# A change to a kernel

A Trainium2 kernel in raw Bass for eight cores. Each change is traced through the code before it is run; then its result is given, and at the end why.

## The inputs

From the reference program:

~~~python
D_MODEL = 1024
BATCH = 8
SEQ = 2048
DEPTH = 1
DEC_BATCH = 128
DEC_SEQ = 4
CONV_DIM = D_MODEL
CONV_WIDTH = 31
SSM_EXPAND = 2
SSM_DIM = SSM_EXPAND * D_MODEL
SSM_HEAD_DIM = 64
SSM_HEADS = SSM_DIM // SSM_HEAD_DIM
SSM_GROUPS = 8
SSM_STATE = 128
SSM_CONV_WIDTH = 4
SSM_CHUNK = 128
SSM_XBC = SSM_DIM + 2 * SSM_GROUPS * SSM_STATE
IN_SIZES = (CONV_DIM, CONV_DIM, CONV_DIM, SSM_DIM, SSM_XBC, SSM_HEADS, D_MODEL, D_MODEL)
IN_PROJ_DIM = 3 * CONV_DIM + SSM_DIM + SSM_XBC + SSM_HEADS + 2 * D_MODEL
EPS = 1e-6
def setup_inputs(seed: int = 0) -> dict:
    key = jax.random.key(seed)
    ks = jax.random.split(key, 26)
    f32 = jnp.float32
    def nrm(k, shape, s):
        return jax.random.normal(k, shape, f32) * s
    dt0 = jnp.exp(jax.random.uniform(ks[19], (DEPTH, SSM_HEADS), f32,
                                     minval=math.log(1e-3), maxval=math.log(1e-1)))
    return {
        'x_prompt': nrm(ks[0], (BATCH, SEQ, D_MODEL), 1.0),
        'x_sample': nrm(ks[1], (DEC_BATCH, DEC_SEQ, D_MODEL), 1.0),
        'c_prompt': nrm(ks[2], (BATCH, D_MODEL), 1.0),
        'c_sample': nrm(ks[3], (DEC_BATCH, D_MODEL), 1.0),
        'state_conf_conv': nrm(ks[4], (DEPTH, DEC_BATCH, CONV_WIDTH - 1, CONV_DIM), 1.0),
        'state_ssm_conv': nrm(ks[5], (DEPTH, DEC_BATCH, SSM_CONV_WIDTH - 1, SSM_XBC), 1.0),
        'state_ssm': nrm(ks[6], (DEPTH, DEC_BATCH, SSM_HEADS, SSM_HEAD_DIM, SSM_STATE), 0.1),
        'w_ada': nrm(ks[7], (DEPTH, D_MODEL, 3 * D_MODEL), 0.1 * D_MODEL ** -0.5),
        'b_ada': nrm(ks[8], (DEPTH, 3 * D_MODEL), 0.01),
        'g_pre': 1.0 + nrm(ks[9], (DEPTH, D_MODEL), 0.01),
        'g_post': 1.0 + nrm(ks[10], (DEPTH, D_MODEL), 0.01),
        'w_in': nrm(ks[11], (DEPTH, D_MODEL, IN_PROJ_DIM), D_MODEL ** -0.5),
        'conf_dw_w': nrm(ks[12], (DEPTH, CONV_WIDTH, CONV_DIM), CONV_WIDTH ** -0.5),
        'conf_dw_b': nrm(ks[13], (DEPTH, CONV_DIM), 0.01),
        'conf_ln_g': 1.0 + nrm(ks[14], (DEPTH, CONV_DIM), 0.01),
        'conf_ln_b': nrm(ks[15], (DEPTH, CONV_DIM), 0.01),
        'w_conf_out': nrm(ks[16], (DEPTH, CONV_DIM, D_MODEL), CONV_DIM ** -0.5),
        'ssm_dw_w': nrm(ks[17], (DEPTH, SSM_CONV_WIDTH, SSM_XBC), SSM_CONV_WIDTH ** -0.5),
        'ssm_dw_b': nrm(ks[18], (DEPTH, SSM_XBC), 0.01),
        'ssm_dt_bias': dt0 + jnp.log(-jnp.expm1(-dt0)),
        'ssm_a_log': jnp.log(jax.random.uniform(ks[20], (DEPTH, SSM_HEADS), f32, minval=1.0, maxval=16.0)),
        'ssm_d': 1.0 + nrm(ks[21], (DEPTH, SSM_HEADS), 0.01),
        'ssm_norm_g': 1.0 + nrm(ks[22], (DEPTH, SSM_DIM), 0.01),
        'w_ssm_out': nrm(ks[23], (DEPTH, SSM_DIM, D_MODEL), SSM_DIM ** -0.5),
        'w_o': nrm(ks[24], (DEPTH, D_MODEL, D_MODEL), D_MODEL ** -0.5),
    }
~~~

## The kernel

This version passes the check below. Parts that the changes do not touch are left out, as marked.

~~~python
import contextlib
import numpy as np
import concourse.bass as bass
import concourse.mybir as mybir
from concourse.bass_utils import run_bass_kernel_spmd
F32 = mybir.dt.float32
BF16 = mybir.dt.bfloat16
AF = mybir.ActivationFunctionType
ALU = mybir.AluOpType
D = 1024
NCORE = 8
SEQ = 2048
# ... lines 13 to 17 left out
PC_SDW, PC_GPRE, PC_GPOST, PC_BADA, PC_LNG, PC_LNB, PC_SDWB, PC_NG = (0, 128, 136, 144, 168, 176, 184, 216)
K_ID, K_TRI, K_SUT, K_PRM, K_DTB, K_A, K_D, K_CT, K_BD, K_SAME, K_SEQ, K_N = (
    0, 128, 256, 384, 616, 648, 680, 696, 832, 896, 960, 976)
class Tally:
    def __init__(self, sem, step, known):
        self.sem, self.step, self.known, self.n, self.at = sem, step, known, 0, {}
    def up(self, *key):
        self.n += self.step
        self.at[key] = self.n
        return self.sem, self.step
# ... lines 28 to 34 left out
    def total(self):
        if self.known is None:
            return self.sem, 1
        return self.sem, max(self.known.values())
def v3(ap, a):
    return ap.rearrange("p (a b) -> p a b", a=a)
# ... lines 41 to 52 left out
def build_pass(known):
# ... lines 54 to 56 left out
    def tally(name, step=1):
        t = Tally(stack.enter_context(nc.semaphore(name)), step, None if known is None else known[name])
        tallies[name] = t
        return t
    def ring(name, n):
        return [tally("%s%d" % (name, i), 16) for i in range(n)]
    def din(name, shape):
        return nc.dram_tensor(name, list(shape), F32, kind="ExternalInput").ap()
    def dout(name, shape):
        return nc.dram_tensor(name, list(shape), F32, kind="ExternalOutput").ap()
    xp = din("xp", [SEQ, D])
    xs_in = din("xs", [64, D])
    kf = din("kf", [128, K_N])
    kb = din("kb", [128, 1408])
    w_dt = din("w_dt", [128, 8, 32])
    w_ada = din("w_ada", [12, 128, 8, 256])
    ka = din("ka", [128, 384])
    w_vg = din("w_vg", [2, 128, 8192])
    w_gt = din("w_gt", [8, 128, 1024])
    w_tc = din("w_tc", [8, 128, 2048])
    w_wg = din("w_wg", [8, 128, 6144])
    w_c1 = din("w_c1", [8, 128, 2048])
    w_c2 = din("w_c2", [8, 128, 3072])
    w_wo = din("w_wo", [2, 128, 4096])
    st_conf = din("st_conf", [16, 30, D])
    st_cs = din("st_cs", [2, 4, 32, 18, 128])
    st_xT = din("st_xT", [8, 128, 192])
    st_h = din("st_h", [16, 2048, 128])
    st_hT = din("st_hT", [8, 4, 128, 1024])
# ... lines 86 to 90 left out
    o_xtail = dout("o_xtail", [128, 96])
    o_xraw = dout("o_xraw", [8, 128, 256])
# ... lines 93 to 98 stand in the diff
        for d_ in shape[1:]:
            n *= d_
        off = (place[0] + 31) // 32 * 32
        place[0] = off + n * (4 if dtype == F32 else 2)
        assert place[0] <= 229344, (name, place[0])
        return nc.alloc_sbuf_tensor_at(name, list(shape), dtype, offset=off)[:]
    ps = [stack.enter_context(nc.psum_tensor("ps%d" % i, [128, 512], F32))[:] for i in range(8)]
    def psb(i):
        return ps[i].bitcast(BF16)
    r0 = [16512]
# ... lines 109 to 115 stand in the diff
    modT = sb("modT", [128, 24, 17], F32, r0)
    G_all = sb("G_all", [128, 8, 17], F32, r0)
    wdt = sb("wdt", [128, 8, 32], BF16, r0)
    epsb = sb("epsb", [128, 1], F32, r0)
    ssx = sb("ssx", [128, 3, 4], F32, r0)
    ssd = sb("ssd", [128, 4, 5], F32, r0)
    dts = sb("dts", [64, 6, 32], F32, r0)
    xtail = sb("xtail", [128, 8, 4, 3], F32, r0)
    yns0 = (r0[0] + 31) // 32 * 32
    yn_s = sb("yn_s", [128, 16, 64], BF16, r0)
# ... lines 126 to 132 left out
    x0 = r0[0]
# ... lines 134 to 138 left out
    dtv, ecv, cdv, dendv, ncum = (dt_all[:, i] for i in range(5))
# ... lines 140 to 145 left out
    cvb, quads = v3(KA[:, 0:256], 2), KA[:, 256:384]
    mst = sb("mst", [128, 3, 82], F32, pa)
    pa1 = [x0]
    wa = [sb("wa%d" % i, [128, 8, 256], F32, pa1) for i in range(3)]
    xt = [sb("xt%d" % i, [128, 1024], F32, pa1) for i in range(4)]
    assert pa1[0] <= x0 + 82 * 512
    pa1 = [x0 + 82 * 512]
    wv1 = sb("wv1", [128, 8192], BF16, pa1)
# ... lines 154 to 165 stand in the diff
    wgt = [sb("wgt%d" % i, [128, 1024], BF16, [RB0 + 2048 * i]) for i in range(6)]
    U5 = [sb("U5%d" % i, [128, 8, 83], BF16, [RB0 + 12288 + 1344 * i]) for i in range(2)]
# ... lines 168 to 171 left out
    assert pa2[0] <= ex0 + 8192
    wv = (wv0, wv1)
    pb = [x0]
# ... lines 175 to 177 left out
    Dg = sb("Dg", [128, 4, 4, 128], BF16, pb)
    xdt = [sb("xdt%d" % i, [128, 4, 256], BF16, pb) for i in range(2)]
# ... lines 180 to 186 stand in the diff
    HTbf = [sb("HTbf%d" % i, [128, 256], BF16, pb) for i in range(2)]
    Hd = sb("Hd", [128, 256], F32, pb)
# ... lines 189 to 232 left out
    pe_done, act_done, dve_done, pool_done = tally("pe_done"), tally("act_done"), tally("dve_done"), tally("pool_done")
    kf_in, kb_in, hist_in = tally("kf_in", 16), tally("kb_in", 16), tally("hist_in", 16)
    wada_in, x_in, w_in_ = ring("wada_in", 3), ring("x_in", 4), ring("w_in", 2)
# ... lines 236 to 245 stand in the diff
        return (i + 1) % 2 if kind == "wg" else i % 2
    def wtile(kind, i):
        return rb[slot(kind, i)][:, 0:COLS[kind]]
    def w_ready(kind, i):
        return w_in_[slot(kind, i)][kind, i]
# ... lines 251 to 257 stand in the diff
    ORDER += [("gt", j) for j in range(15, 25)] + [("stat", 0)] + [("gt", j) for j in range(25, 30)]
    for j in range(34):
        ORDER += [("ln", j)] + ([("gt", 30 + j)] if j < 10 else [])
    def ends(z):
        h, a = divmod(8 * z, 128)
# ... lines 263 to 267 left out
    def rows(i):
# ... lines 269 to 317 left out
    with nc.Block() as block:
        @block.tensor
        def _(e):
# ... lines 321 to 355 left out
            def vg(n):
# ... lines 357 to 360 left out
                if n in (0, 17):
                    e.wait_ge(*vg_in[h].total())
# ... lines 363 to 368 left out
                ins.then_inc(*pe_done.up("vg", n))
# ... lines 370 to 377 left out
            def cums():
                e.wait_ge(*dve_done["dtl"])
                e.wait_ge(*dve_done["modT", 1])
                for bank, w in ((ps[5], trib), (ps[7], onesb)):
                    e.matmul(bank, lhsT=w, rhs=dth.rearrange("p a b -> p (a b)"), start=True, stop=False)
# ... lines 383 to 388 stand in the diff
                e.wait_ge(*dve_done["ex", z])
                e.wait_ge(*act_done["ex", z])
                for j in range(8):
# ... lines 392 to 405 left out
                    elif j == 7:
                        ins.then_inc(*pe_done.up("tp", z))
# ... lines 408 to 443 left out
            for i in range(8):
                ada(i)
                if i == 3:
                    e.wait_ge(*kb_in.total())
            turn(0)
            pro(0)
            for k in range(4):
                pro(k + 1)
                for i in range(4 * k, 4 * k + 4):
                    vg(i)
                if k:
                    ada(7 + k)
            vg(16)
# ... lines 457 to 460 left out
            for kind, n in ORDER:
                if kind == "vg":
# ... lines 463 to 468 stand in the diff
                    gate(n)
                elif kind == "stat":
# ... lines 471 to 473 left out
            def item(k, u, j):
                g, s = divmod(u, 4)
                w = v3(wtile("wg", g), 8)
# ... lines 477 to 504 left out
            def xtok(u):
                e.wait_ge(*dve_done["cbm", u])
                for c in range(4):
                    for j in range(2):
# ... lines 509 to 524 stand in the diff
                if n:
                    e.wait_ge(*dve_done["ytok", n - 1])
                for h in range(4):
                    e.matmul(ps[7][:, h * 64:(h + 1) * 64], lhsT=MT[c % 2][:, h, :], rhs=xdt[u % 2][:, c, h * 64:(h + 1) * 64],
# ... lines 529 to 627 left out
            def merge(kind, dc, k):
                m = 5 * dc + k + (40 if kind == "c2" else 0)
                if k == 0:
                    e.wait_ge(*w_ready(kind, dc))
# ... lines 632 to 637 left out
                if kind == "c2" and dc == 0:
                    e.wait_ge(*(yn_in.total() if k < NB else dve_done["yn_s", 7]))
# ... lines 640 to 679 left out
        def _(e):
            e.wait_ge(*kf_in["kf"])
            e.activation(out=scT, in_=scT, func=AF.Silu).then_inc(*act_done.up("scT"))
            e.activation(out=a_bc, in_=a_bc, func=AF.Exp).then_inc(*act_done.up("a_bc"))
            e.wait_ge(*pool_done["ones"])
            def rms(k, np_):
                w = 4 if k < NB else 1
                e.wait_ge(*dve_done["ss", k])
                e.activation(out=ssx[0:np_, 1, 0:w], in_=ssx[0:np_, 0, 0:w], func=AF.Ln, bias=epsb[0:np_, :], scale=1.0 / D).then_inc(
                    *act_done.up("ln", k))
                e.wait_ge(*act_done["ln", k])
                e.activation(out=ssx[0:np_, 2, 0:w], in_=ssx[0:np_, 1, 0:w], func=AF.Exp, scale=-0.5).then_inc(*act_done.up("rs", k))
            def pro(k):
# ... lines 693 to 697 left out
                for q in range(4):
                    r = 4 * k + q
                    e.wait_ge(*pe_done["xt", k, q])
                    for kc in (2 * q, 2 * q + 1):
                        ins = e.activation(out=hT[:, kc, blk(k)], in_=psb(4 + r % 3)[:, (kc % 2) * 512:(kc % 2) * 512 + 512], func=AF.Identity,
                                           bias=modT[:, kc, 0:1], scale=G_all[:, kc, 0:1])
                    ins.then_inc(*act_done.up("hT", r))
            def glu(n):
                np_ = rows(tile(n)[1])[1]
                e.wait_ge(*pe_done["vg", n])
# ... lines 708 to 710 left out
            def spread(z):
                e.wait_ge(*tc_in[z // 4 % 2][z // 4])
                e.wait_ge(*pool_done["zero"])
                if z >= 2:
                    e.wait_ge(*pe_done["tp", z - 2])
# ... lines 716 to 737 left out
            def row(r):
                e.wait_ge(*pe_done["ada", 2 * r + 1])
                e.activation(out=modR[:, 512 * r:512 * r + 512], in_=ps[r if r < 4 else 7][0:17, :], func=AF.Copy).then_inc(*act_done.up("mr", r))
# ... lines 741 to 755 left out
            e.activation(out=dtn_s, in_=dtn_s, func=AF.Exp).then_inc(*act_done.up("dtx"))
            e.wait_ge(*act_done["dtx"])
            e.activation(out=dtv, in_=ncum, func=AF.Ln, bias=1.0)
            e.activation(out=dt_s, in_=dtn_s, func=AF.Ln, bias=1.0).then_inc(*act_done.up("dtl"))
            spread(0)
            for kind, n in ORDER:
                if kind == "vg":
                    glu(n)
                elif kind == "cq":
                    e.wait_ge(*pe_done["cq"])
                    e.activation(out=ecv, in_=v3(ps[5], 16), func=AF.Exp)
                    e.activation(out=cdv, in_=v3(ps[7], 16), func=AF.Exp)
                    e.activation(out=e_s, in_=ps[6][0:64, 32:64], func=AF.Exp).then_inc(*act_done.up("ec"))
# ... lines 769 to 774 stand in the diff
                elif kind == "gt":
                    gate(n)
                elif kind == "stat":
                    e.wait_ge(*dve_done["var"])
                    e.activation(out=mst[:, 1, :], in_=mst[:, 2, :], func=AF.Ln, bias=epsb).then_inc(*act_done.up("lnv"))
                    e.wait_ge(*act_done["lnv"])
                    e.activation(out=mst[:, 1, :], in_=mst[:, 1, :], func=AF.Exp, scale=-0.5).then_inc(*act_done.up("rstdv"))
# ... lines 782 to 784 left out
            def item(k, u, j):
# ... lines 786 to 788 left out
                if k == "p":
# ... lines 790 to 793 left out
                    e.activation(out=xpad[u % 2][:, j, 3:515], in_=bank, func=AF.Copy).then_inc(*act_done.up("ev", "p", u, j))
                elif k == "c":
                    if u >= 2 and j < 2:
                        e.wait_ge(*dve_done["t1", u - 2])
                    col = PC_SDWB + CH(g, j)
                    e.activation(out=xact[u % 2][:, j, :], in_=bank, func=AF.Silu, bias=prm[:, col:col + 1]).then_inc(
# ... lines 800 to 802 left out
                        e.wait_ge(*pool_done["yg", u - 2])
                    e.activation(out=zs[u % 2][:, j, :], in_=bank, func=AF.Silu).then_inc(*act_done.up("ev", "z", u, j))
# ... lines 805 to 817 stand in the diff
                    e.wait_ge(*pe_done["py", n - 2])
                if u % 4 == 0 and c == 0:
# ... lines 820 to 822 left out
                e.activation(out=HTbf[c % 2], in_=HT[u // 4 % 2], func=AF.Copy).then_inc(*act_done.up("HTb", n))
            def epi(u, part):
# ... lines 825 to 831 left out
                else:
# ... lines 833 to 835 left out
                    e.activation(out=rstd, in_=ps[pp_bank("pms", u, 0)], func=AF.Ln, bias=epsb, scale=1.0 / 256.0).then_inc(
                        *act_done.up("ev", "pms", u, 0))
                    e.wait_ge(*act_done["ev", "pms", u, 0])
                    e.activation(out=rstd, in_=rstd, func=AF.Exp, scale=-0.5).then_inc(*act_done.up("rstd", u))
            def step(g, k, i):
                if k == "f":
# ... lines 842 to 846 left out
                    e.activation(out=raw_s.rearrange("p a b -> p (a b)"), in_=ps[2][:, 0:256], func=AF.Copy).then_inc(*act_done.up("raw", g))
                    e.activation(out=zs_s.rearrange("p a b -> p (a b)"), in_=ps[2][:, 256:384], func=AF.Silu).then_inc(*act_done.up("zs_s", g))
                elif k == "c":
# ... lines 850 to 853 left out
                    for j in range(4):
                        col = PC_SDWB + CH(g, j)
                        ins = e.activation(out=xact_s[:, j, :], in_=ps[2][:, 64 * j:64 * j + 64], func=AF.Silu, bias=prm[:, col:col + 1])
                    ins.then_inc(*act_done.up("xact_s", g))
                elif k == "b2":
# ... lines 859 to 862 left out
                    e.activation(out=E_s.rearrange("p a b -> p (a b)"), in_=ps[2][0:64, 0:256], func=AF.Exp).then_inc(*act_done.up("E_s", g))
                    e.activation(out=cdc, in_=ps[2][:, 256:288], func=AF.Exp).then_inc(*act_done.up("cdc", g))
# ... lines 865 to 869 left out
                elif k == "ms":
# ... lines 871 to 873 left out
                    e.activation(out=rs_s, in_=ps[2][:, 0:64], func=AF.Ln, bias=epsb, scale=1.0 / 256.0).then_inc(*act_done.up("rsl", g))
                    e.wait_ge(*act_done["rsl", g])
                    e.activation(out=rs_s, in_=rs_s, func=AF.Exp, scale=-0.5).then_inc(*act_done.up("rs_s", g))
            for n in range(-1, 33):
                for s in range(8):
# ... lines 879 to 899 left out
                    if n + 1 < 32 and s == 5:
                        e.wait_ge(*pe_done["ptb", n + 1])
                        e.activation(out=Btok[(n + 1) % 2], in_=v3(psb(4)[:, 0:512], 4), func=AF.Copy).then_inc(*act_done.up("Btok", n + 1))
# ... lines 903 to 905 left out
            for m in range(80):
                if m == 45:
# ... lines 908 to 910 left out
                    for half in range(2):
                        e.wait_ge(*pe_done["gg", 2 + half])
                        e.activation(out=GGs[:, half * 512:half * 512 + 512], in_=ps[(7, 2)[half]][0:64, :], func=AF.Copy).then_inc(
# ... lines 914 to 921 left out
            for i in range(17):
# ... lines 923 to 934 left out
                e.activation(out=ssd[0:np_, i % 4, 3:4], in_=ssd[0:np_, i % 4, 2:3], func=AF.Ln, bias=epsb[0:np_, :], scale=1.0 / D).then_inc(
                    *act_done.up("oln", i))
                e.wait_ge(*act_done["oln", i])
                e.activation(out=ssd[0:np_, i % 4, 4:5], in_=ssd[0:np_, i % 4, 3:4], func=AF.Exp, scale=-0.5).then_inc(*act_done.up("ors", i))
        @block.vector
        def _(e):
# ... lines 941 to 943 left out
            e.wait_ge(*kb_in.total())
            def pro(k):
# ... lines 946 to 958 left out
                else:
# ... lines 960 to 966 left out
                    e.tensor_tensor(out=g4(st4), in0=psb(5)[:, 0:512].rearrange("p (a b c) -> p a b c", a=8, b=16),
                                    in1=G_all[:, :, 1:17].unsqueeze(3).broadcast_to([128, 8, 16, 4]), op=ALU.mult).then_inc(*dve_done.up("st4"))
                    e.wait_ge(*dve_done["st4"])
                    e.tensor_tensor(out=g4(hT[:, :, SEQ:NT]), in0=g4(st4), in1=modT[:, 0:8, 1:17].unsqueeze(3).broadcast_to([128, 8, 16, 4]),
                                    op=ALU.add).then_inc(*dve_done.up("hTs"))
# ... lines 972 to 985 left out
            def spread(z):
                e.wait_ge(*tc_in[z // 4 % 2][z // 4])
                e.wait_ge(*pool_done["zero"])
                if z >= 2:
                    e.wait_ge(*pe_done["tp", z - 2])
                for c in (0, 1):
                    r = slice(32 * c, 32 * c + 32)
                    ins = e.tensor_copy(out=Tx[z % 2][r, :, :, r], in_=Tc[z // 4 % 2][r, 8 * (z % 4):8 * (z % 4) + 8])
                ins.then_inc(*dve_done.up("ex", z))
            def conv_out(n):
                h, a = n // 22, 6 * (n % 22)
                w = min(6, 128 - a)
                e.wait_ge(*pe_done["tb", n])
# ... lines 999 to 1004 stand in the diff
                                in1=cvb[:, h:h + 1, a:a + w].broadcast_to([128, 82, w]), op=ALU.add).then_inc(*dve_done.up("tv", n))
            def moments(h, b0, b1):
# ... lines 1007 to 1027 left out
            e.tensor_tensor(out=modT[:, 0:16, :], in0=v3(ps[7][:, 0:272], 16), in1=prm[:, PC_BADA:PC_BADA + 16].unsqueeze(2).broadcast_to([128, 16, 17]),
                            op=ALU.add).then_inc(*dve_done.up("modT", 0))
            e.wait_ge(*dve_done["modT", 0])
            e.scalar_tensor_tensor(out=G_all, in0=modT[:, 8:16, :], scalar=1.0,
                                   in1=prm[:, PC_GPRE:PC_GPRE + 8].unsqueeze(2).broadcast_to([128, 8, 17]),
                                   op0=ALU.add, op1=ALU.mult).then_inc(*dve_done.up("G_all"))
# ... lines 1034 to 1039 left out
            e.tensor_tensor(out=modT[:, 16:24, :], in0=v3(ps[7][:, 272:408], 8),
                            in1=prm[:, PC_BADA + 16:PC_BADA + 24].unsqueeze(2).broadcast_to([128, 8, 17]), op=ALU.add).then_inc(
# ... lines 1042 to 1044 left out
            e.tensor_tensor(out=dtm_s, in0=ps[6][0:64, 0:32], in1=dtb_bc[0:64, :], op=ALU.add).then_inc(*dve_done.up("dtp"))
# ... lines 1046 to 1048 left out
            e.wait_ge(*act_done["dtl"])
            e.scalar_tensor_tensor(out=dtv, in0=dendv, scalar=0.0, in1=dtv, op0=ALU.max, op1=ALU.add)
            e.scalar_tensor_tensor(out=dt_s, in0=dtm_s, scalar=0.0, in1=dt_s, op0=ALU.max, op1=ALU.add).then_inc(*dve_done.up("dt"))
# ... lines 1052 to 1055 left out
            e.tensor_copy(out=dth, in_=dtav).then_inc(*dve_done.up("dth"))
            e.wait_ge(*dve_done["dth"])
            e.tensor_tensor(out=dtl, in0=dtav, in1=dth, op=ALU.subtract).then_inc(*dve_done.up("dtl"))
            spread(0)
            for kind, n in ORDER:
                if kind == "vg":
# ... lines 1062 to 1064 left out
                elif kind == "cq":
                    e.wait_ge(*act_done["ec"])
                    e.tensor_scalar(out=ncum, in0=v3(ps[5], 16), scalar1=-1.0, scalar2=None, op0=ALU.mult)
                    e.tensor_copy(out=dtm_s, in_=ps[6][0:64, 32:64]).then_inc(*dve_done.up("ncum"))
# ... lines 1069 to 1074 stand in the diff
                    for b in ends(n):
                        conv_out(b)
# ... lines 1077 to 1088 left out
                elif kind == "stat":
# ... lines 1090 to 1094 left out
                    e.scalar_tensor_tensor(out=mst[:, 2, :], in0=ps[7][:, 82:164], scalar=1.0 / 16.0, in1=mst[:, 2, :], op0=ALU.mult,
                                           op1=ALU.subtract).then_inc(*dve_done.up("var"))
                elif kind == "ln":
# ... lines 1098 to 1102 left out
            def mt(u, c):
                n = 4 * u + c
                e.wait_ge(*act_done["E", n])
# ... lines 1106 to 1113 stand in the diff
                if n:
                    e.wait_ge(*dve_done["ytok", n - 1])
# ... lines 1116 to 1119 left out
                e.tensor_tensor(out=HT[u // 4 % 2], in0=Hd, in1=ps[3][:, 0:256], op=ALU.add).then_inc(*dve_done.up("H", n))
# ... lines 1121 to 1123 left out
                e.tensor_tensor(out=ytok[u % 2][:, c, :], in0=ytmp, in1=ps[7][:, 0:256], op=ALU.add).then_inc(*dve_done.up("ytok", n))
# ... lines 1125 to 1135 left out
            def ynorm(u):
# ... lines 1137 to 1140 left out
                for j in range(2):
                    col = PC_NG + 2 * g + j
# ... lines 1143 to 1145 left out
            def step(g, k, i):
                b4 = lambda t, w: t[:, 4 * g:4 * g + 4].unsqueeze(2).broadcast_to([64, 4, w])
                if k == "x":
# ... lines 1149 to 1151 left out
                    e.tensor_tensor(out=hq(xdt_s), in0=hq(psb(2)[0:64, 0:256]), in1=b4(dt_s, 64), op=ALU.mult).then_inc(*dve_done.up("xdt_s", g))
                    e.tensor_copy(out=Bt_s, in_=psb(2)[0:64, 256:384]).then_inc(*dve_done.up("Bt_s", g))
                    e.wait_ge(*dve_done["xdt_s", g])
                    e.tensor_tensor(out=hq(xdtd_s), in0=hq(xdt_s), in1=b4(dend_s, 64), op=ALU.mult).then_inc(*dve_done.up("xdtd_s", g))
                elif k == "b1":
# ... lines 1157 to 1162 left out
                    e.tensor_tensor(out=MT_s, in0=E_s, in1=cb_s.unsqueeze(1).broadcast_to([64, 4, 64]), op=ALU.mult).then_inc(*dve_done.up("MT_s", g))
# ... lines 1164 to 1168 left out
                elif k == "Y":
                    e.wait_ge(*pe_done["Y", "s", g, i])
                    if i:
                        e.wait_ge(*dve_done["ya", g, i - 1])
                        e.tensor_tensor(out=yts, in0=yts, in1=ps[2][0:64, 0:256], op=ALU.add).then_inc(*dve_done.up("ya", g, i))
# ... lines 1174 to 1177 left out
                    if i == 3:
# ... lines 1179 to 1182 left out
                        e.tensor_tensor(out=yk, in0=yts, in1=yacc, op=ALU.add).then_inc(*dve_done.up("yk", g))
                elif k == "S":
# ... lines 1185 to 1187 left out
                    e.tensor_tensor(out=h, in0=h, in1=ps[2], op=ALU.add).then_inc(*dve_done.up("S", g, i))
# ... lines 1189 to 1198 left out
                elif k == "ms":
                    e.wait_ge(*act_done["rs_s", g])
                    for j in range(2):
                        col = PC_NG + 2 * g + j
# ... lines 1203 to 1206 left out
            for n in range(-1, 33):
                for s in range(8):
# ... lines 1209 to 1222 left out
                    if n + 1 < 32:
                        if s == 6:
                            e.wait_ge(*pe_done["pcb", n + 1])
                            if n >= 0:
                                e.wait_ge(*dve_done["MT", 4 * n + 3])
                            e.tensor_tensor(out=cbm, in0=v3(ps[4], 4), in1=tri.unsqueeze(1).broadcast_to([128, 4, 128]), op=ALU.mult).then_inc(
# ... lines 1229 to 1237 left out
            for m in range(80):
                dc, k = divmod(m % 40, 5)
                if m == 41:
# ... lines 1241 to 1244 left out
                    e.tensor_tensor(out=g4(ggr_s), in0=modT[:, 16:24, 1:17].unsqueeze(3).broadcast_to([128, 8, 16, 4]),
                                    in1=gp.unsqueeze(2).unsqueeze(3).broadcast_to([128, 8, 16, 4]), op=ALU.mult).then_inc(*dve_done.up("ggr"))
# ... lines 1247 to 1250 left out
            for i in range(17):
# ... lines 1252 to 1254 left out
                e.tensor_tensor(out=s_[:, 2:3], in0=s_[:, 0:1], in1=s_[:, 1:2], op=ALU.add).then_inc(*dve_done.up("oss", i))
# ... lines 1256 to 1264 left out
        def _(e):
            e.dma_start(out=KB, in_=kb).then_inc(*kb_in.up("kb"))
# ... lines 1267 to 1275 left out
            def fetch(kind, i):
                e.dma_start(out=wtile(kind, i), in_=SRC[kind][i]).then_inc(*w_in_[slot(kind, i)].up(kind, i))
# ... lines 1278 to 1286 left out
            def line_up(z):
# ... lines 1288 to 1290 left out
                if z >= 2:
                    e.wait_ge(*pe_done["tp", z - 2])
# ... lines 1293 to 1301 left out
            e.wait_ge(*pe_done["vg", 16])
# ... lines 1303 to 1317 left out
            e.wait_ge(*pe_done["tp", 31])
# ... lines 1319 to 1325 left out
            def taps4(g):
                for j in (2, 3, 0, 1):
# ... lines 1328 to 1330 left out
                    e.tensor_tensor(out=Dg[:, j], in0=identb.unsqueeze(1).broadcast_to([128, 4, 128]),
                                    in1=prm[:, c0_:c0_ + 97:32].unsqueeze(2).broadcast_to([128, 4, 128]), op=ALU.mult).then_inc(
# ... lines 1333 to 1352 left out
            def masked_b(g, q):
# ... lines 1354 to 1356 left out
                e.tensor_tensor(out=Bm, in0=Bt_s.unsqueeze(1).broadcast_to([64, 4, 128]),
                                in1=seqm[:, 4 * q:4 * q + 4].unsqueeze(2).broadcast_to([64, 4, 128]), op=ALU.mult).then_inc(*pool_done.up("Bm", g, q))
# ... lines 1359 to 1366 left out
            def sample(g, s, b):
                if (b, s) == (0, 0):
# ... lines 1369 to 1372 left out
                    e.tensor_copy(out=dtaB.rearrange("p j (h q) -> p (j h) q", h=2),
                                  in_=dta_s[:, 4 * g:4 * g + 4].unsqueeze(2).broadcast_to([64, 4, 64])).then_inc(*pool_done.up("R1_s", g))
# ... lines 1375 to 1381 left out
                elif (b, s) == (0, 7):
# ... lines 1383 to 1385 left out
                    e.tensor_tensor(out=Cm, in0=xact_s[:, 3, :].unsqueeze(1).broadcast_to([128, 16, 64]), in1=bmk, op=ALU.mult).then_inc(
# ... lines 1387 to 1412 left out
                    old(g + 1, 1)
            e.wait_ge(*dve_done["vt", 33])
# ... lines 1415 to 1420 stand in the diff
            for n in range(-1, 33):
                for s in range(8):
# ... lines 1423 to 1457 left out
            for dc in range(8):
                for k in range(5):
                    m = 40 + 5 * dc + k
                    e.wait_ge(*dve_done["mg", m])
                    e.tensor_tensor(out=merged[:, dc, blk(k)], in0=merged[:, dc, blk(k)], in1=sgc[m % 2][:, 0:wid(k)], op=ALU.add).then_inc(
# ... lines 1463 to 1468 left out
            for i in range(17):
# ... lines 1470 to 1472 left out
                e.tensor_tensor(out=ot[i % 4][0:np_, :], in0=ot[i % 4][0:np_, :], in1=xo[i % 4][0:np_, :], op=ALU.add).then_inc(
                    *pool_done.up("y", i))
        @block.sync
        def _(e):
# ... lines 1477 to 1484 left out
            def write_u(n):
                h, i = tile(n)
                e.wait_ge(*dve_done["u", n])
                t = ust[n % 4].rearrange("p (c g) -> p c g", c=4)
                if i < 16:
                    for q in range(4):
                        e.dma_start(out=ud[h, :, :, 4 * i + q, :].rearrange("c t g -> t c g"), in_=t[32 * q:32 * q + 32]).then_inc(
                            *ud_out[n % 4].up("ud", n))
                else:
                    if h == 0:
                        e.wait_ge(*cs_in.total())
                    for s in range(16):
                        b, t0 = seq_at(s)
                        e.dma_start(out=ud[h, :, t0:t0 + 4, b, :].rearrange("c t g -> t c g"), in_=t[4 * s:4 * s + 4]).then_inc(
                            *ud_out[n % 4].up("ud", n))
                if i >= 15:
                    dst, src = (o_up, usp[98:128, :]) if i == 15 else (o_us, usp[0:64, :])
                    e.dma_start(out=dst[:, 512 * h:512 * h + 512], in_=src).then_inc(*up_out[i - 15].up(h))
# ... lines 1503 to 1531 left out
            for n in range(8, 12):
                write_u(n)
# ... lines 1534 to 1537 left out
            for n in range(12, 17):
                write_u(n)
            written(12, 13, 14, 15)
# ... lines 1541 to 1547 stand in the diff
            read_u(1, 0)
            for n in range(30, 34):
                write_u(n)
# ... lines 1551 to 1558 left out
                    e.dma_start(out=h0f[q % 2][:, j], in_=src).then_inc(*h0f_in[q % 2].up(g, q))
            def store_h(g, q):
                e.wait_ge(*dve_done["S", g, 2 * q + 1])
# ... lines 1562 to 1568 stand in the diff
                g, b = divmod(n, 4)
                for s in range(8):
                    if n >= 2 and s == 2:
                        u = n - 2
                        e.wait_ge(*dve_done["yn", u])
                        e.dma_start(out=ynd[:, 2 * (u // 4):2 * (u // 4) + 2, blk(u % 4)], in_=ynst[u % 2]).then_inc(*yn_out[u % 2].up(u))
                    if n >= 4 and b == 0 and s == 0:
                        e.wait_ge(*dve_done["H", 16 * (g - 1) + 15])
# ... lines 1577 to 1582 stand in the diff
                    if (b, s) in ((2, 0), (2, 4), (3, 2)):
                        store_h(g, {(2, 0): 0, (2, 4): 1, (3, 2): 2}[b, s])
                    if (b, s) in ((2, 1), (2, 6)):
# ... lines 1586 to 1598 left out
            for t in [*yn_out, *ht_out, raw_out, *hs_out]:
                e.wait_ge(*t.total())
# ... lines 1601 to 1618 left out
            for t in [*up_out, xtail_out, conf_out, raw_out, *ht_out, *hs_out, *yn_out, *y_out]:
                e.wait_ge(*t.total())
# ... lines 1621 to 1625 left out
def packed_constants(inp):
# ... lines 1627 to 1630 left out
    kf[:, K_ID:K_ID + 128] = np.eye(128)
    kf[:, K_TRI:K_TRI + 128] = i[:, None] <= i[None, :]
    kf[:, K_SUT:K_SUT + 128] = i[:, None] > i[None, :]
    rows = [inp["ssm_dw_w"][0].reshape(128, 128)]
    rows += [inp[n][0].reshape(-1, 128) for n in ("g_pre", "g_post", "b_ada", "conf_ln_g", "conf_ln_b", "ssm_dw_b", "ssm_norm_g")]
    kf[:, K_PRM:K_PRM + 232] = np.concatenate(rows, axis=0).T
    kf[:, K_DTB:K_DTB + 32] = inp["ssm_dt_bias"][0]
    kf[:, K_A:K_A + 32] = inp["ssm_a_log"][0]
    kf[:, K_D:K_D + 16] = np.repeat(inp["ssm_d"][0].reshape(16, 2).T, 64, axis=0)
    kf[:64, K_BD:K_BD + 64] = same & (t[:, None] <= t[None, :])
    kf[:64, K_SAME:K_SAME + 64] = same
    kf[:64, K_SEQ:K_SEQ + 16] = t[:, None] // 4 == np.arange(16)[None, :]
    kb = np.zeros((128, 1408), np.float32)
# ... lines 1644 to 1650 stand in the diff
    f = np.ascontiguousarray
    w = inp["w_in"][0]
    def piece(cols):
        return cols.reshape(-1, 128, cols.shape[1]).transpose(1, 0, 2)
    def flat(*tiles):
        return np.concatenate([piece(t).reshape(128, -1) for t in tiles], axis=1)
    def cols(off, i, n=128):
        return w[:, off + n * i:off + n * i + n]
    kf, kb = packed_constants(inp)
# ... lines 1660 to 1725 left out
~~~

## The check

Each version is built for the chip and then run in the instruction-level simulator with its race detector on. The run must end, and the outputs must be finite and agree with the reference within bounds. A version can fail by a data race, a semaphore race, a deadlock, NaN or inf, wrong values, a read of memory that it has not written, or a refusal by the build. The simulator fills memory that was never written with NaN and refuses most reads of bytes that still belong to an earlier tile.

## Change 1, to the kernel above

~~~diff
--- before.py
+++ after.py
@@ -93,6 +93,7 @@
     o_hT = dout("o_hT", [8, 128, 256])
     o_hs = dout("o_hs", [16, 2048, 128])
     ynd = nc.dram_tensor("ynd", [128, 16, SEQ], BF16, kind="Internal").ap()
+    cumd = nc.dram_tensor("cumd", [3, 32, 16, 128], BF16, kind="Internal").ap()
     ud = nc.dram_tensor("ud", [2, 4, 32, 82, 128], BF16, kind="Internal").ap()
     def sb(name, shape, dtype, place):
         n = 1
@@ -109,7 +110,7 @@
     KF = sb("KF", [128, K_N], F32, r0)
     KB = sb("KB", [128, 1408], BF16, r0)
     identb, trib, bmk = KB[:, 0:128], KB[:, 128:256], s16(KB[:, 256:1280])
-    negm = KB[:, 1280:1408]
+    hind = KB[:, 1280:1284]
     dth = sb("dth", [128, 16, 32], BF16, r0)
     dtl = sb("dtl", [128, 16, 32], BF16, r0)
     onesb = sb("onesb", [128, 128], BF16, r0)
@@ -154,12 +155,15 @@
     ust = [sb("ust%d" % i, [128, 512], BF16, pa1) for i in range(4)]
     sgl = [sb("sgl%d" % i, [128, 512], F32, pa1) for i in range(2)]
     usp = sb("usp", [128, 512], F32, pa1)
-    dtav = sb("dtav", [128, 16, 32], F32, list(pa1))
+    pa3 = list(pa1)
+    dtav = sb("dtav", [128, 16, 32], F32, pa3)
+    cpt = sb("cpt", [128, 3, 512], BF16, pa3)
+    cst = sb("cst", [128, 3, 4, 128], BF16, pa3)
     xn = sb("xn", [128, 4, 1024], BF16, pa1)
     st4 = sb("st4", [128, 8, 64], F32, list(pa1))
     xst = sb("xst", [64, 1024], F32, pa1)
     xns = sb("xns", [64, 1024], BF16, pa1)
-    assert pa1[0] <= x0 + 164 * 512
+    assert pa1[0] <= x0 + 164 * 512 and pa3[0] <= pa1[0]
     U4 = sb("U4", [128, 82, 128], BF16, [v0])
     modR = sb("modR", [17, 3072], F32, [v0 + 5 * NT * 2])
     wv0 = sb("wv0", [128, 8192], BF16, [RB0])
@@ -180,7 +184,8 @@
     xdtd = sb("xdtd", [128, 4, 256], BF16, pb)
     Btok = [sb("Btok%d" % i, [128, 4, 128], BF16, pb) for i in range(2)]
     cbm = sb("cbm", [128, 4, 128], F32, pb)
-    Et = [sb("Et%d" % i, [128, 4, 128], F32, pb) for i in range(2)]
+    RH = sb("RH", [128, 2048], BF16, pb)
+    LH = sb("LH", [128, 512], BF16, pb)
     MT = [sb("MT%d" % i, [128, 4, 128], BF16, pb) for i in range(2)]
     ytmp = sb("ytmp", [128, 256], F32, pb)
     ytok = [sb("ytok%d" % i, [128, 4, 256], BF16, pb) for i in range(2)]
@@ -236,10 +241,13 @@
     ka_in, vg_in, gt_in, tc_in = tally("ka_in", 16), ring("vg_in", 2), ring("gt_in", 6), ring("tc_in", 2)
     ud_out, u4_in, cs_in, up_out = ring("ud_out", 4), ring("u4_in", 3), tally("cs_in", 16), ring("up_out", 2)
     h0f_in, h0T_in, hs_out, yn_out = ring("h0f_in", 2), ring("h0T_in", 2), ring("hs_out", 2), ring("yn_out", 2)
+    cum_out, row_in = tally("cum_out", 16), ring("row_in", 2)
     ht_out, raw_out = ring("ht_out", 2), tally("raw_out", 16)
     xtail_out, conf_out, yn_in = tally("xtail_out", 16), tally("conf_out", 16), tally("yn_in", 16)
     xs_in_ = tally("xs_in", 16)
     xo_in, y_out = ring("xo_in", 4), ring("y_out", 4)
+    def rows15(u):
+        return slice(64 * (u % 2), 64 * (u % 2) + 15)
     SRC = {"wg": w_wg, "c1": w_c1, "c2": w_c2, "wo": w_wo}
     COLS = {"wg": 6144, "c1": 2048, "c2": 3072, "wo": 4096}
     def slot(kind, i):
@@ -251,7 +259,7 @@
     GO = (6, 7, 5, 4, 0, 1, 2, 3)
     ORDER = [("vg", 17), ("vg", 18), ("cq", 0)]
     for j in range(8):
-        ORDER += [("vg", 19 + j), ("tp", 2 * j), ("tp", 2 * j + 1)]
+        ORDER += [("vg", 19 + j), ("tp", 2 * j), ("tp", 2 * j + 1)] + ([("ct", j)] if j < 2 else [])
     ORDER += [("vg", 27 + j) for j in range(7)] + [("gt", j) for j in range(6)]
     for j in range(16):
         ORDER += [("tp", 16 + j)] + [("gt", 6 + i) for i in range(9 * j // 16, 9 * (j + 1) // 16)]
@@ -383,6 +391,17 @@
                     e.matmul(bank, lhsT=w, rhs=dtl.rearrange("p a b -> p (a b)"), start=False, stop=True)
                 e.matmul(ps[6][0:64, 32:64], lhsT=bdtri, rhs=dta_s, start=True, stop=True)
                 e.matmul(ps[6][0:64, 64:96], lhsT=samem, rhs=dta_s, start=True, stop=True).then_inc(*pe_done.up("cq"))
+            def ct(r):
+                if r == 0:
+                    e.wait_ge(*dve_done["cpt"])
+                    e.wait_ge(*act_done["ec"])
+                else:
+                    e.wait_ge(*act_done["cst", 0])
+                for p in ((0, 1), (2,))[r]:
+                    for b in range(4):
+                        a = 512 * (p % 2) + 128 * b
+                        ins = e.transpose(psb(7)[:, a:a + 128], cpt[:, p, 128 * b:128 * b + 128], identb)
+                ins.then_inc(*pe_done.up("ct", r))
             def toep(z):
                 h, a = divmod(8 * z, 128)
                 e.wait_ge(*pool_done["ul", z])
@@ -463,6 +482,8 @@
                     vg(n)
                 elif kind == "cq":
                     cums()
+                elif kind == "ct":
+                    ct(n)
                 elif kind == "tp":
                     toep(n)
                 elif kind == "gt":
@@ -509,16 +530,14 @@
                         ins = e.transpose(v3(psb(4), 4)[:, c, j * 128:(j + 1) * 128], xact[u % 2][:, j, c * 128:(c + 1) * 128], identb)
                 ins.then_inc(*pe_done.up("ptx", u))
             def seg(u, c):
-                g, s = divmod(u, 4)
-                if 4 * u + c >= 2:
-                    e.wait_ge(*act_done["E", 4 * u + c - 2])
-                e.matmul(v3(ps[5 + c % 2], 4), lhsT=identb, rhs=negm.unsqueeze(1).broadcast_to([128, 4, 128]), start=True, stop=False)
-                for h in range(4):
-                    col = slice(4 * g + h, 4 * g + h + 1)
-                    for t in (dth, dtl):
-                        ins = e.matmul(ps[5 + c % 2][:, h * 128:(h + 1) * 128], lhsT=t[:, 4 * s + c, col].broadcast_to([128, 128]), rhs=trib,
-                                       start=False, stop=(h == 3 and t is dtl))
-                ins.then_inc(*pe_done.up("seg", 4 * u + c))
+                n = 4 * u + c
+                if n >= 2:
+                    e.wait_ge(*dve_done["MT", n - 2])
+                if c == 0:
+                    e.wait_ge(*row_in[u % 2][u])
+                r = rows15(u)
+                e.matmul(ps[5 + c % 2], lhsT=LH[r, 128 * c:128 * c + 128], rhs=RH[r, 512 * c:512 * c + 512], start=True, stop=True).then_inc(
+                    *pe_done.up("seg", n))
             def back(u, c):
                 n = 4 * u + c
                 e.wait_ge(*dve_done["MT", n])
@@ -769,6 +788,11 @@
                     e.wait_ge(*dve_done["dendd"])
                     e.activation(out=dendv, in_=dendv, func=AF.Exp).then_inc(*act_done.up("dend"))
                     e.activation(out=dend_s, in_=dend_s, func=AF.Exp).then_inc(*act_done.up("dend_s"))
+                elif kind == "ct":
+                    e.wait_ge(*pe_done["ct", n])
+                    w = (1024, 512)[n]
+                    e.activation(out=cst.rearrange("p a b q -> p (a b q)")[:, 1024 * n:1024 * n + w], in_=psb(7)[:, 0:w], func=AF.Copy).then_inc(
+                        *act_done.up("cst", n))
                 elif kind == "tp":
                     if n + 1 < 32:
                         spread(n + 1)
@@ -805,13 +829,7 @@
             def decay(u, c):
                 n = 4 * u + c
                 e.wait_ge(*pe_done["seg", n])
-                if n >= 2:
-                    e.wait_ge(*dve_done["MT", n - 2])
-                g, s = divmod(u, 4)
-                for h in range(4):
-                    ins = e.activation(out=Et[c % 2][:, h, :], in_=ps[5 + c % 2][:, h * 128:(h + 1) * 128], func=AF.Exp,
-                                       bias=ncum[:, 4 * s + c, 4 * g + h:4 * g + h + 1])
-                ins.then_inc(*act_done.up("E", n))
+                e.activation(out=ps[5 + c % 2], in_=ps[5 + c % 2], func=AF.Exp).then_inc(*act_done.up("E", n))
             def state(u, c):
                 n = 4 * u + c
                 if n >= 2:
@@ -999,6 +1017,7 @@
                 if n == 0:
                     e.wait_ge(*ka_in["ka"])
                 if n == 22:
+                    e.wait_ge(*cum_out.total())
                     for t in up_out:
                         e.wait_ge(*t.total())
                 e.tensor_tensor(out=Y4[:, h, :, a:a + w], in0=ps[4 + n % 3][:, 0:82 * w].rearrange("p (g b) -> p b g", g=w),
@@ -1069,6 +1088,14 @@
                     e.wait_ge(*dve_done["ncum"])
                     e.tensor_tensor(out=dendv, in0=v3(ps[7], 16), in1=ncum, op=ALU.add)
                     e.tensor_tensor(out=dend_s, in0=ps[6][0:64, 64:96], in1=dtm_s, op=ALU.subtract).then_inc(*dve_done.up("dendd"))
+                    cp, ig = [cpt[:, p].rearrange("p (g i h) -> p i g h", g=8, i=16) for p in range(3)], lambda t: t.rearrange("p i (g h) -> p i g h", g=8)
+                    e.tensor_copy(out=cp[0], in_=ig(ncum)).then_inc(*dve_done.up("cp", 0))
+                    e.wait_ge(*dve_done["cp", 0])
+                    e.tensor_tensor(out=ig(dtav), in0=ig(ncum), in1=cp[0], op=ALU.subtract).then_inc(*dve_done.up("cr", 0))
+                    e.wait_ge(*dve_done["cr", 0])
+                    e.tensor_copy(out=cp[1], in_=ig(dtav)).then_inc(*dve_done.up("cp", 1))
+                    e.wait_ge(*dve_done["cp", 1])
+                    e.tensor_tensor(out=cp[2], in0=ig(dtav), in1=cp[1], op=ALU.subtract).then_inc(*dve_done.up("cpt"))
                 elif kind == "tp":
                     if n + 1 < 32:
                         spread(n + 1)
@@ -1106,8 +1133,8 @@
                 e.wait_ge(*dve_done["cbm", u])
                 if n >= 2:
                     e.wait_ge(*pe_done["py", n - 2])
-                e.tensor_tensor(out=MT[c % 2], in0=Et[c % 2], in1=cbm[:, c:c + 1, :].broadcast_to([128, 4, 128]), op=ALU.mult).then_inc(
-                    *dve_done.up("MT", n))
+                e.scalar_tensor_tensor(out=MT[c % 2], in0=v3(ps[5 + c % 2], 4), scalar=1.0, in1=cbm[:, c:c + 1, :].broadcast_to([128, 4, 128]),
+                                       op0=ALU.min, op1=ALU.mult).then_inc(*dve_done.up("MT", n))
             def back(u, c):
                 n = 4 * u + c
                 e.wait_ge(*pe_done["py", n])
@@ -1415,6 +1442,10 @@
             e.wait_ge(*act_done["dend_s"])
             zero_state(0)
             taps4(0)
+            e.memset(LH, -1.0)
+            for c in range(4):
+                ins = e.tensor_copy(out=v3(RH[:, 512 * c:512 * c + 512], 4), in_=hind.unsqueeze(2).broadcast_to([128, 4, 128]))
+            ins.then_inc(*pool_done.up("rows"))
             e.dma_start(out=hist_s.rearrange("p a b c -> p (a b c)"), in_=st_xT[0]).then_inc(*hist_in.up(0))
             old(0, 0)
             old(0, 1)
@@ -1541,7 +1572,12 @@
             read_u(0, 1)
             written(16)
             read_u(0, 2)
-            for n in range(17, 30):
+            for n in range(17, 22):
+                write_u(n)
+            e.wait_ge(*act_done["cst", 1])
+            for p in range(3):
+                e.dma_start(out=cumd[p].rearrange("(b u) r q -> (u r) b q", b=4), in_=cst[:, p]).then_inc(*cum_out.up(p))
+            for n in range(22, 30):
                 write_u(n)
             written(26, 27, 28, 29)
             read_u(1, 2)
@@ -1562,7 +1598,18 @@
                 for j in range(2):
                     dst = o_hs[4 * q:4 * q + 4, 256 * g + 128 * j:256 * g + 128 * j + 128, :].rearrange("b p n -> p b n")
                     e.dma_start(out=dst, in_=h0f[q % 2][:, j]).then_inc(*hs_out[q % 2].up(g, q))
+            def load_rows(u):
+                if u >= 2:
+                    e.wait_ge(*pe_done["seg", 4 * (u - 2) + 3])
+                a = 64 * (u % 2)
+                for p in range(3):
+                    e.dma_start(out=v3(LH[a + 4 * p:a + 4 * p + 4, :], 4), in_=cumd[p, u].rearrange("(c h) q -> h c q", c=4)).then_inc(
+                        *row_in[u % 2].up(u))
+                e.dma_start(out=RH[a + 12:a + 15, :], in_=cumd[:, u].rearrange("p r q -> p (r q)")).then_inc(*row_in[u % 2].up(u))
             e.wait_ge(*dve_done["vt", 33])
+            e.wait_ge(*pool_done["rows"])
+            load_rows(0)
+            load_rows(1)
             load_h(0, 0)
             load_h(0, 1)
             for n in range(0, 33):
@@ -1577,6 +1624,8 @@
                         e.dma_start(out=o_hT[g - 1], in_=HT[(g - 1) % 2]).then_inc(*ht_out[(g - 1) % 2].up(g - 1))
                     if n == 32:
                         continue
+                    if s == 3 and 1 <= n < 31:
+                        load_rows(n + 1)
                     if (b, s) == (0, 5):
                         e.wait_ge(*act_done["raw", g])
                         e.dma_start(out=o_xraw[g], in_=raw_s.rearrange("p a b -> p (a b)")).then_inc(*raw_out.up("raw", g))
@@ -1644,7 +1693,7 @@
     kb[:, 0:128] = np.eye(128)
     kb[:, 128:256] = i[:, None] <= i[None, :]
     kb[:, 256:1280] = (np.arange(16)[:, None] == t[None, :] // 4).reshape(1, 1024)
-    kb[:, 1280:1408] = -1e30 * (i[:, None] > i[None, :])
+    kb[:, 1280:1284] = (i[:, None] % 64 < 12) & (i[:, None] % 4 == np.arange(4)[None, :])
     return kf, kb
 def make_in_maps(inputs):
     inp = {n: np.asarray(a, dtype=np.float32) for n, a in inputs.items()}
~~~

### Trace

1. The hunks, in order.
 - New DRAM tensor `cumd` [3,32,16,128].
 - `negm` becomes `hind`, 4 columns of `KB`.
 - `cpt` and `cst` are placed after `dtav` on a branch `pa3`.
 - `Et` (4096 bytes) becomes `RH` (4096) plus `LH` (1024).
 - New tallies `cum_out`, `row_in[2]`, and helper `rows15`.
 - `ORDER` gains `("ct",0)` and `("ct",1)`; PE transposes go to bank 7 and ACT evacuates them to `cst`.
 - `seg` becomes one K=15 matmul into bank 5 or 6; `decay` is an in-place Exp in PSUM.
 - DVE splits `ncum` into three bf16 pieces; `conv_out(22)` waits on `cum_out`.
 - `mt` reads PSUM with min and mult.
 - Pool fills `LH` and `RH`; sync stores `cumd` and runs `load_rows`.
 - `kb` columns 1280:1284 change.

2. Does the matmul give the same exponent? Rows 0..11 of `LH` hold piece p of `ncum` for head h at row 4p+h. `hind` is 1 where `i % 64 < 12` and `i % 4` equals h, so these rows sum to ncum[h,i]. Rows 12..14 of `LH` keep -1.0, and `RH` there holds the three pieces over (c h q), giving -ncum[h,q]. The sum is cum_q - cum_i, the old `dth`/`dtl` product plus the old bias. Three bf16 pieces carry about 24 bits.

3. Layout of the path. `cp` maps (i,g,h) to column 64g+4i+h. With i=4s+c and u=4g+s this is 16u+4c+h = 16u+r. Transpose block b covers columns 128b.., so its partition is 16u'+r with u=8b+u'. The store `"(b u) r q -> (u r) b q"` with b=4 agrees. `load_rows` splits r as `(c h)`, matching `LH[r, 128 * c:...]`; flattened `RH` gives 512c+128h+q, matching the rhs slice.

4. Space for `cpt` and `cst`: 2048+3072+3072 = 8192 bytes, exactly `xn` (4*1024*2). The assertion on `pa3` holds. Old `xn` readers are PE transposes issued before `cums`; DVE writes `cpt` after `act_done["ec"]`, which follows `pe_done["cq"]`, a later count on the same PE semaphore. Closed.

5. DVE chain: `cp[0]`, wait; `dtav` overwritten with the residue, wait `cr`; `cp[1]`, wait; `cp[2]`. Each dependent read has its wait, as needed because the Trainium skill's VectorE page says the pipeline drain does not protect same-engine read-after-write. Overwriting `dtav` is safe against its printed readers: the `dtl` subtraction is behind the PE wait that leads to `ec`.

6. Bank 7. `ct(0)` fills 2*4*128 = 1024 bf16, one whole bank. Earlier readers are `cdv` on ACT, covered by `ec`, and `dendv` on DVE, covered because `cpt` is a later count than `dendd`. `ct(1)` reuses columns 0:512 after `act_done["cst", 0]`. The later `stat` use of bank 7 comes after toeps that wait `act_done["ex", z]` with counts above `cst 1`. Output dtype matches the bf16 input, with even unit-step runs: legal.

7. Does the build loop hang? Sync waits `act_done["cst", 1]` after `write_u(21)`. ACT reaches it after vg 20, tp 2 and tp 3, before glu 21; those need reads issued earlier (`read_u(0, 2)`). PE `ct(0)` needs only `cpt` and `ec`, and `ct(1)` only `act_done["cst", 0]`. `conv_out(22)` starts h=1, long after. No cycle in the printed lines.

8. Overwriting `cst`: `conv_out(22)` waits `cum_out.total()`, all three stores, before touching the h=1 half of `Y4`. Reading `cumd`: `load_rows(0)` comes after `dve_done["vt", 33]`, a later DVE count than that wait. DRAM read-after-write is therefore ordered by completion.

9. `row_in`: four DMAs of 16 per u, slot u%2. `row_in[u % 2][u]` is the value after the fourth, 64 for u=0, 128 for u=2. DMAs for u=2 are issued after `pe_done["seg", 3]`, itself behind the wait for 64, so no mixed counts. Loads run for n=1..30, that is u=2..31; u=0 and 1 are loaded ahead. For u=31 the wait is seg 4*29+3 = 119. The load at n, s=3 precedes the block for u=n+1.

10. Pool initialises `LH` and `RH` on all partitions, then `rows` is awaited by sync before the DMA overwrites. The pool wait on vt 33 precedes these, with `zero_state` and `taps4` writing the same arena just before. `identb` of `KB` is already read there, so `hind` is loaded. Growth in `pb` is 1024 bytes; its total cannot be formed from the printed lines.

11. Operands: `LH[r]` and `RH[r]` both start at partition 0 or 64, K=15, N=512 fp32 fills one bank. `scalar_tensor_tensor` has one PSUM input and one SBUF input, legal. The in-place Exp writes fp32.

12. Bank 5/6 turnover. `seg(n)` waits `MT` n-2, which waited `E` n-2, so both the Exp and the DVE read are complete before the rewrite. The removed ACT wait on `MT` n-2 guarded `Et`, which is gone; `seg n` still carries it. Could PE lock? MT n-2 needs py n-4. The call order of `seg` and `back` lies in left-out lines; by these waits the requirement is two chunks tighter than before, and a lead of four or more chunks would break it.

13. The mask. The old code added -1e30 before Exp; now entries with i>q have positive exponents. A up to 16 and dt near 0.15 over 128 steps gives about 300, so Exp yields inf in PSUM. Then `op0=ALU.min` with 1.0 gives 1, and `cbm`, multiplied by `tri`, is a finite 0 there: the product is 0, no inf*0. Valid entries have exponent at most about 0, so the clamp changes nothing. The transient inf never reaches `MT`. The stated requirement is on outputs; a check on intermediate inf would hit here.

14. Weighing: arithmetic, layout and ordering close. The riskiest new access is the in-place bank reuse in `seg`, closed by `e.wait_ge(*dve_done["MT", n - 2])`; the residual doubts are the transient inf of step 13 and the hidden `seg`/`back` order. The forecast is a pass.

Verdict before the run: it passes the check (chance of passing: 66 in 100).

### Result

The version produced NaN or inf.

~~~text
NonfiniteError: dt.float32@ps5_set:[[512, 128], [1, 512]]_acted has 2329 nonfinite elements, 3.55377197265625%
~~~

## Trying a fix

Step 13 found this: the unmasked positive exponents overflow in `decay`'s in-place Exp, before `ALU.min`. The message reports 2329 nonfinite elements of the activation's [128, 512] output in bank 5 (`ps5`), 3.55377 percent of 65536. The repair must clamp exponents at zero before Exp.

~~~diff
--- before.py
+++ after.py
@@ -830,5 +830,7 @@
                 n = 4 * u + c
                 e.wait_ge(*pe_done["seg", n])
-                e.activation(out=ps[5 + c % 2], in_=ps[5 + c % 2], func=AF.Exp).then_inc(*act_done.up("E", n))
+                e.activation(out=ps[5 + c % 2], in_=ps[5 + c % 2], func=AF.Relu, scale=-1.0).then_inc(*act_done.up("negE", n))
+                e.wait_ge(*act_done["negE", n])
+                e.activation(out=ps[5 + c % 2], in_=ps[5 + c % 2], func=AF.Exp, scale=-1.0).then_inc(*act_done.up("E", n))
             def state(u, c):
                 n = 4 * u + c
~~~

Relu of the negated sum, then Exp with scale -1.0, gives exp(min(x, 0)), at most 1 everywhere and unchanged for valid entries. The new read-after-write waits on `negE`; `E` still follows the last write, so `mt` and the bank turnover keep their order. No space or cross-engine wait is added. `act_done` gains one count per chunk. A race or ordering fault behind the early stop remains the main risk. Chance of passing: 80 in 100.

The patched version passed the check.

The run confirms that with the exponent clamped at zero before Exp the check no longer meets inf in bank 5, and that no second fault was hidden behind it; the patched version was not run on a chip. The patch removes the inf that the check refuses and keeps the one-product `seg`. By the code's arithmetic the values in `MT` are the same with and without it, so it satisfies the check and mends no wrong output. A clamp at zero was not the only repair, as "must" suggested: a clamp at any bound below about 88, or the old mask term in the sum, would also keep inf out of the Exp. It gives up the single ACT instruction of `decay` for two with a wait between them, and leaves `op0=ALU.min` in `mt` with nothing to clamp.

## Why change 1 failed

The rule is the check's own: a version fails by "NaN or inf", and the result shows that the simulator applies this to an activation's output in PSUM, not to the final outputs alone. Before the change, `negm` put -1e30 wherever i>q into the sum before Exp, so those entries came out 0. By the code's arithmetic min(inf, 1) is 1, times a finite 0 in `cbm`, so only the checker objects (on a chip: not run).

The trace in hindsight. Step 13 went wrong only in its verdict. It estimated an exponent of about 300 and wrote that "Exp yields inf in PSUM", then dismissed this: "The stated requirement is on outputs; a check on intermediate inf would hit here." The check does require finite outputs, but its list of failures names "NaN or inf" without confining it to them. Step 14 then left "the transient inf" as a residual doubt and named the reuse of the banks in `seg` as the riskiest access, although step 13's own number was far past the fp32 limit of about 88.7.

Step 1 had noted that "`negm` becomes `hind`", but step 2 asked only whether the new rows reproduce "the old `dth`/`dtl` product plus the old bias". The removed matmul with `rhs=negm.unsqueeze(1)` was a third term of that sum. The values of `MT` were reasoned correctly: min and `tri` do keep inf out of it. The patched version passed with the layout and the order between engines of steps 3 to 12 unchanged.

To carry over. When a change moves a causal mask from before an Exp to after it, bound the unmasked exponent against about 88 in fp32: this simulator rejects an inf in the activation's own output even if a later min and a zero factor would remove it.
